# A change to a kernel

A Trainium2 kernel in raw Bass. Each change is traced through the code before it is run; then its result is given, and at the end why.

## The inputs

From the reference program:

~~~python
D_MODEL = 1024
BATCH = 1
SEQ = 512
DEPTH = 2
GRID_W = 64
D_MIX = D_MODEL
ATTN_WIDTH = D_MIX // 2
SSD_WIDTH = D_MIX - ATTN_WIDTH
HEAD_DIM = 64
N_Q_HEADS = ATTN_WIDTH // HEAD_DIM
N_KV_HEADS = 2
KV_WIDTH = N_KV_HEADS * HEAD_DIM
Q_BLOCK = 128
ROPE_THETA = 10000.0
ROPE_AXIS_DIM = HEAD_DIM // 2
SSD_HEAD_DIM = 64
SSD_HEADS = SSD_WIDTH // SSD_HEAD_DIM
SSD_GROUPS = 2
D_STATE = 128
D_CONV = 5
CONV_PAD = D_CONV // 2
CHUNK = 128
CONV_CH = SSD_WIDTH + 2 * SSD_GROUPS * D_STATE
DT_MIN = 0.001
DT_MAX = 0.1
D_IN_PROJ = ATTN_WIDTH + 2 * KV_WIDTH + SSD_WIDTH + CONV_CH + 2 * SSD_HEADS
D_FF = -(-8 * D_MODEL // (3 * 256)) * 256
EPS = 1e-6
CTX_LEN = 256
RMS_EPS = 1e-6
N_MOD = 6
SHORT_W = 3
HY_WIDTH = 512
HY_EMB = 33
HY_FF = 64
HY_FAST = 0.3
HY_SLOW = 1.5
HY_TARGET = 1e-2
HY_SHIFT = 0.05
ML_HEADS = 4
ML_HEAD_DIM = 128
ML_WIDTH = ML_HEADS * ML_HEAD_DIM
ML_CHUNK = 64
IN0_COLS = 3 * HY_WIDTH + 4 * ML_WIDTH + 4 * ML_HEADS
MLA_HEADS = 8
MLA_NOPE = 128
def setup_inputs(seed=0):
    out = dict(first_inputs(seed))
    for name, value in second_inputs(seed + 1).items():
        if name != "x":
            out[name + "_2"] = value
    return out
def setup_inputs(seed=0):
    import zlib
    import numpy as np
    out = dict(_drawn_inputs(seed))
    spreads = {}
    factors = {'q_norm_w': 8.0,
     'k_norm_w': 8.0,
     'conv_b': 3.528,
     'ssd_norm_w': 3.073,
     'norm_ffn_w': 3.036,
     'final_norm_w': 2.734,
     'ctx_2': 2.999,
     'ada_b_0_2': 2.719,
     'norm_mix_0_2': 8.0,
     'norm_ffn_0_2': 31.701,
     'hy_conv_b_2': 8.0,
     'hy_fb1_2': 8.0,
     'hy_fb2_2': 8.0,
     'hy_freq_2': 8.0,
     'ml_norm_g_2': 200.0,
     'ffn_conv_b_0_2': 49.492,
     'ada_b_1_2': 3.098,
     'norm_mix_1_2': 38.583,
     'norm_ffn_1_2': 48.178,
     'mla_q_norm_2': 47.778,
     'mla_kv_norm_2': 59.402,
     'ffn_conv_b_1_2': 64.0,
     'final_norm_2': 24.664,
     'ml_conv_w_2': 8.0,
     'ml_gate_b_2': 3.432}
    for name, (base, spread) in spreads.items():
        noise = np.random.default_rng([zlib.crc32(name.encode()), seed]).standard_normal(out[name].shape)
        drawn = base * np.exp(spread * noise) if base else spread * noise
        out[name] = jnp.asarray(drawn.astype(out[name].dtype))
    for name, factor in factors.items():
        out[name] = (out[name] * factor).astype(out[name].dtype)
    return out
~~~

## The kernel

This version passes the check below. Parts that the changes do not touch are left out, as marked.

~~~python
from contextlib import ExitStack, contextmanager
from itertools import count
import numpy as np
import concourse.bass as bass
from concourse import mybir
F32 = mybir.dt.float32
F32R = mybir.dt.float32r
ALU = mybir.AluOpType
ACT = mybir.ActivationFunctionType
AX = mybir.AxisListType
P = 128
D = 1024
KT = D // P
# ... lines 14 to 16 left out
LT = SEQ // P
FF = 2816
FT = FF // P
# ... lines 20 to 24 left out
SEGS = [(0, CTX), (CTX, SEQ)]
# ... lines 26 to 32 left out
    first = FIRST_SEMAPHORE
# ... lines 34 to 38 left out
class Chain:
    def __init__(self, eng, sem):
        self.eng, self.sem, self.n = eng, sem, 0
    def step(self, ins):
        self.n += 1
        ins.then_inc(self.sem, 1)
        self.eng.wait_ge(self.sem, self.n)
class Ring:
    def __init__(self, nc, ctx, tiles):
# ... lines 48 to 51 left out
        self.arrived = [ctx.enter_context(nc.semaphore("weights_arrived_even", num=100)),
                        ctx.enter_context(nc.semaphore("weights_arrived_odd", num=101))]
# ... lines 54 to 63 left out
    def high(self, act, n):
        if n < len(self.tiles):
            w = self.cols(n)
            act.wait_ge(self.arrived[n % 2], 16 * (n // 2 + 1))
            if n >= 2:
                act.wait_ge(self.product, n - 1)
            act.activation(self.hi[:, n % 2, 0:w], self.raw[:, n % 2, 0:w], ACT.Copy).then_inc(self.high_ready, 1)
# ... lines 71 to 76 left out
    def products(self, pe, n, outs, pairs, before=None):
# ... lines 78 to 89 left out
class Modulation:
    def __init__(self, nc, ctx, weights, out, place):
# ... lines 92 to 95 left out
        self.arrived = [ctx.enter_context(nc.semaphore("ada_even", num=105)),
                        ctx.enter_context(nc.semaphore("ada_odd", num=106))]
        self.used = ctx.enter_context(nc.semaphore("ada_used", num=107))
        self.ready = ctx.enter_context(nc.semaphore("conditions_ready", num=108))
        self.loads = self.computed = 0
        self.first = {}
# ... lines 102 to 108 left out
    def compute(self, dve):
# ... lines 110 to 113 left out
        if a < self.tiles:
# ... lines 115 to 119 left out
            dve.tensor_tensor_reduce(out=self.tile[:, a % 2], in0=self.tile[:, a % 2], in1=self.cond[:, 1], scale=1.0,
                                     scalar=0.0, op0=ALU.mult, op1=ALU.add,
                                     accum_out=self.out[:, a, 1:2]).then_inc(self.used, 1)
class ShiftRows:
# ... lines 124 to 140 left out
    def compute(self, dve):
        a, self.computed = self.computed, self.computed + 1
        if 0 <= a < self.n:
# ... lines 144 to 146 left out
            dve.tensor_tensor_reduce(out=self.prod[:], in0=self.tile[:, a % 2], in1=self.row[:], scale=1.0, scalar=0.0,
                                     op0=ALU.mult, op1=ALU.add, accum_out=self.cols[:, a:a + 1]).then_inc(used, 1)
# ... lines 149 to 186 left out
    def __init__(self, nc, K, R, place, M=None, mix=()):
        self.nc, self.K, self.R, self.place, self.M = nc, K, R, place, M
        self.mix = dict.fromkeys(mix)
        self.counts = dict.fromkeys(SIGNALS, 0)
        self.first = R.at
# ... lines 192 to 209 left out
    def slot(self, t, a, w):
        return self.banks[:, 2 * (t % 3):2 * (t % 3) + 2].rearrange("p b c -> p (b c)")[:, a:a + w]
# ... lines 212 to 252 left out
class Norm:
    def __init__(self, Z, segs, after):
        self.Z, self.segs, self.after = Z, segs, after
# ... lines 256 to 260 left out
        self.before = 0
    def use(self, tiles):
        self.before = tiles
    def sums(self, pe):
        Z, S = self.Z, self.Z.K["squares"][:, self.span]
# ... lines 266 to 277 left out
    def invert(self, dve):
# ... lines 279 to 281 left out
        dve.reciprocal(cols, cols).then_inc(Z.rstd_ready, 1)
# ... lines 283 to 319 left out
class Enter(Stage):
# ... lines 321 to 326 left out
    def scalar(self, act):
        Z, H, S = self.Z, self.H, self.Z.K["squares"]
# ... lines 329 to 339 left out
    def vector(self, dve):
        Z, H, S = self.Z, self.H, self.Z.K["squares"][:, self.span]
# ... lines 342 to 354 left out
class Residual(Stage):
# ... lines 356 to 359 left out
        self.scaled, self.H, self.squares, self.after, self.kept, self.ada = scaled, H, squares, after, kept, ada
        self.twice = twice
        self.first, self.t0 = Z.take_tiles(tiles)
# ... lines 363 to 379 left out
    def square(self, act, j):
        out = self.sq[:, j % 2] if j else self.total
        if self.twice:
            act.activation(out[:, 0:TOK], self.x[:, j], ACT.Square)
            return act.activation(out[:, TOK:TOK + SEQ], self.x[:, j, LAT], ACT.Square,
                                  scale=self.twice.weight[:, j:j + 1])
# ... lines 386 to 421 left out
    def vector(self, dve):
        Z, H = self.Z, self.H
        def follow(j):
# ... lines 425 to 430 left out
            if self.squares and j:
                S = self.total
# ... lines 433 to 466 left out
class Up(Stage):
    def __init__(self, Z, f0, H, hid, norm=None, h_base=None, conv=None, ada=False, rows=None):
        self.rows = rows
        self.Z, self.f0, self.H, self.hid, self.norm, self.h_base, self.conv, self.ada = Z, f0, H, hid, norm, h_base, conv, ada
        self.first, self.t0 = Z.take_tiles(2 * HALF)
# ... lines 472 to 539 left out
    def vector(self, dve):
        Z, K = self.Z, self.Z.K
        pieces = self.H.pieces
        def low(i):
            dve.wait_ge(Z.hidden_hi, self.hi0 + i + 1)
            dve.tensor_tensor(self.hid[1][:, i, 0:self.total], self.ht[:, i % 2, 0:self.total],
                              self.hid[0][:, i, 0:self.total].bitcast(F32), ALU.subtract).then_inc(Z.hidden_split, 1)
# ... lines 547 to 571 left out
        def convolved(i):
# ... lines 573 to 578 left out
            scale = lambda p: K["rstd"][:, self.H.tokens[p][0]:self.H.tokens[p][0] + self.H.tokens[p][1]]
# ... lines 580 to 645 left out
        self.first, self.t0 = Z.take_tiles(len(kinds))
# ... lines 647 to 719 left out
        Z, K, H = self.Z, self.Z.K, self.H
# ... lines 721 to 777 left out
class Twice:
# ... lines 779 to 785 left out
        self.after = after
# ... lines 787 to 789 left out
        self.before = tiles
# ... lines 791 to 808 left out
        act.activation(self.cols(6, 10), self.cols(6, 10), ACT.Sqrt, scale=1.0 / D,
                       bias=Z.K["eps"]).then_inc(Z.root_ready, 1)
    def invert(self, dve):
        Z = self.Z
        dve.wait_ge(Z.root_ready, self.root0 + 1)
        dve.reciprocal(self.cols(0, 6), self.cols(0, 6)).then_inc(Z.rstd_ready, 1)
# ... lines 815 to 819 left out
        dve.reciprocal(self.cols(6, 10), self.cols(6, 10)).then_inc(Z.fine_mean, 1)
# ... lines 821 to 885 left out
class Plain(Stage):
    def __init__(self, Z, tiles, rhs, form, high, low, rest=None, paired=None, also=None, after=None, home=None):
        self.also, self.after, self.home = also, after, home
        self.Z, self.n, self.rhs, self.form = Z, tiles, rhs, form
        self.pair, self.rest, self.paired = (high, low), rest, tiles if paired is None else paired
        self.first, self.t0 = Z.take_tiles(tiles)
# ... lines 892 to 903 left out
    def scalar(self, act):
# ... lines 905 to 907 left out
        for j in range(self.n):
# ... lines 909 to 912 left out
            if self.also and j == 8:
                act.wait_ge(Z.mix["values_in"], 16)
                act.activation(self.also.high[:], self.also.w[:], ACT.Copy).then_inc(Z.mix["values_hi"], 1)
# ... lines 916 to 932 left out
class Latents:
# ... lines 934 to 940 left out
        self.rows = Z.K["squares"]
# ... lines 942 to 955 left out
        Z, on = self.Z, self.Z.mix
# ... lines 957 to 973 left out
    def scalar(self, act, j):
        Z, on = self.Z, self.Z.mix
        if j < self.KV + self.Q:
            act.wait_ge(Z.drained, self.out0 + j + 1)
            if j >= self.KV:
                n = j - self.KV
                act.activation(self.q[0][:, n], self.tokens(j), ACT.Copy,
                               scale=self.q_gain[:, n:n + 1]).then_inc(on["q_hi"], 1)
# ... lines 982 to 999 left out
    def vector(self, dve, j):
        Z, on = self.Z, self.Z.mix
# ... lines 1002 to 1006 left out
        if j == 2:
            dve.wait_ge(on["latent_root"], 1)
            dve.reciprocal(self.kv_cols, self.kv_cols).then_inc(on["latent_inverted"], 1)
# ... lines 1010 to 1019 left out
        if j == 5:
            dve.wait_ge(on["latent_root"], 2)
            dve.reciprocal(self.q_cols, self.q_cols).then_inc(on["latent_inverted"], 1)
# ... lines 1023 to 1026 left out
        self.Z, self.w, self.high, self.low, self.source, self.after = Z, w, high, low, source, after
# ... lines 1028 to 1030 left out
class Values(Stage):
# ... lines 1032 to 1044 left out
        Z, on, H = self.Z, self.Z.mix, self.latents.kv
# ... lines 1046 to 1067 left out
    def scalar(self, act):
        on, W = self.Z.mix, self.weights
        def high(n):
            act.wait_ge(on["rope_turned"], n + 1)
            if n == 0:
                last = act.activation(self.keys_hi, self.keys, ACT.Copy)
            else:
                for m, r in enumerate(self.ROWS):
                    last = act.activation(self.stacked[r, 2 * n - 2 + m], self.queries[r, n - 1], ACT.Copy)
            last.then_inc(on["rope_hi"], 1)
# ... lines 1078 to 1084 left out
    def vector(self, dve):
        Z, on = self.Z, self.Z.mix
        chain = Chain(dve, on["rope_step"])
        def low(n):
            dve.wait_ge(on["rope_hi"], n + 1)
            if n == 0:
                dve.tensor_tensor(self.keys_lo, self.keys, self.keys_hi.bitcast(F32),
                                  ALU.subtract).then_inc(on["rope_lo"], 1)
                return
            for m, r in enumerate(self.ROWS):
                last = dve.tensor_tensor(self.stacked[self.ROWS[1 - m], 2 * n - 2 + m], self.queries[r, n - 1],
                                         self.stacked[r, 2 * n - 2 + m].bitcast(F32), ALU.subtract)
            last.then_inc(on["rope_lo"], 1)
# ... lines 1098 to 1107 left out
def attention(nc, K, heads, keys, scale, score_parts, values, vrows, out, probs_at, turned_at):
# ... lines 1109 to 1111 left out
    with ExitStack() as ctx:
        pr = nc.alloc_sbuf_tensor_at(unique("probs"), [P, 2, keys], F32, offset=probs_at)
        sm = nc.alloc_sbuf_tensor_at(unique("rows"), [P, 2, 4], F32, offset=probs_at + 2 * keys * ROW)
        pt = nc.alloc_sbuf_tensor_at(unique("probs_t"), [P, 2, kt, SEQ], F32, offset=turned_at)
        ps = ctx.enter_context(nc.psum_tensor(unique("scores"), [P, 2, nb, 512], F32))
        pT = ctx.enter_context(nc.psum_tensor(unique("turned"), [P, nb, 4, P], F32))
        po = ctx.enter_context(nc.psum_tensor(unique("mixed"), [P, 2, 512], F32))
        NQ = 4 * heads
        with stage(nc, "scores_ready", "max_ready", "exp_done", "probs_ready", "turned", "turned_copied",
# ... lines 1121 to 1190 left out
            def _(act):
                def copy(n):
# ... lines 1193 to 1197 left out
                    for b in range(nb):
                        c0, c1 = 4 * b, min(4 * b + 4, kt)
                        last = act.activation(pt[:, h % 2, c0:c1, q0:q0 + P], pT[:, b, 0:c1 - c0], ACT.Copy)
                    last.then_inc(turned_copied, 1)
                def high(h):
                    row = 64 * (h % 2) if vrows == 64 else 0
                    act.wait_ge(mixed_ready, h + 1)
                    act.activation(out(h)[0], po[row:row + vrows, h % 2], ACT.Copy).then_inc(mixed_hi, 1)
                for n in range(NQ):
# ... lines 1207 to 1211 left out
                    act.activation(dst, src, ACT.Exp, bias=sm[:, n % 2, 1:2], scale=scale[:, n % 4:n % 4 + 1],
                                   accum_out=sm[:, n % 2, 2:3]).then_inc(exp_done, 1)
                    if n:
                        copy(n - 1)
                    if n % 4 == 1 and n > 4:
                        high(n // 4 - 1)
                copy(NQ - 1)
                high(heads - 1)
# ... lines 1220 to 1225 left out
        at, n, s = min(due, key=lambda d: d[:2])
        due[due.index((at, n, s))] = (next(s, None), n, s)
IN_TILES = ["k", "q0", "q1", "q2", "q3", "v", "dt", "x0", "x1", "x2", "x3", "b0", "b1", "c0", "c1", "z0", "z1", "z2", "z3"]
# ... lines 1229 to 1241 stand in the diff
              "diag_exp": 8, "weights": 8, "scaled_c": 8, "y": 8, "skipped": 8, "gated": 4, "mix_squares": 4,
              "mix_sums": 1, "roots": 1, "inverses": 1, "spreads": 2, "finished": 4, "fine_hi": 4, "fine_lo": 4}
    def __init__(self, Z, c, layer, H, norm, h_base):
        self.Z, self.c, self.layer, self.H, self.norm, self.h_base = Z, c, layer, H, norm, h_base
        self.first, self.t0 = Z.take_tiles(len(IN_TILES))
        self.pace, self.lag, self.free = 1.2, 1.0, 22
        self.on = Z.mix
        norm.use(self.t0)
        at = [0]
        def buf(name, shape, dtype=F32, offset=None):
            size = int(np.prod(shape[1:])) * ROW
            if offset is None:
                offset = at[0]
                at[0] += -(-size // LINE) * LINE
            b = Z.buffer(name, shape, offset, dtype)
            b_at[name] = offset
            return b
# ... lines 1259 to 1262 left out
        self.att_lo = buf("attention_lo", [P, 4, SEQ], F32R)
        self.att_hi = buf("attention_hi", [P, 4, SEQ], F32R, b_at["qkv"] + SEQ * ROW)
# ... lines 1265 to 1269 left out
        self.S = buf("states", [P, 2, 3, SEQ])
        self.bt = buf("b_tokens", [P, 2, LT, P])
        self.sc = buf("bc_scores", [P, 2, LT, P])
# ... lines 1273 to 1280 stand in the diff
        self.sq4 = buf("first_squares", [P, 2, SEQ], F32, b_at["turned_tile"])
        self.rc = buf("head_scales", [P, 40])
        self.sm = buf("softmax_cols", [P, 4, 4])
# ... lines 1284 to 1303 left out
    def wait(self, eng, name, n):
        eng.wait_ge(self.on[name], self.COUNTS[name] * self.layer + n)
# ... lines 1306 to 1309 left out
    def bank(self, n):
        return self.Z.banks[:, n]
# ... lines 1312 to 1315 left out
    def ready(self, pe, k):
        if k < 4:
            self.wait(pe, "out_lo", 4 * k + 4)
# ... lines 1319 to 1338 left out
        Z, on, R = self.Z, self.on, self.Z.R
# ... lines 1340 to 1364 left out
        Z, on, R, c = self.Z, self.on, self.Z.R, self.c
# ... lines 1366 to 1392 left out
        Z, on, R, K = self.Z, self.on, self.Z.R, self.Z.K
# ... lines 1394 to 1433 left out
    def rope_scalar(self, act):
        Z, on, K = self.Z, self.on, self.Z.K
        pn = self.bank(7)
        for i in range(5):
# ... lines 1438 to 1442 left out
            if i == 0:
                yield -3.6
                self.wait(act, "head_sums", 1)
                act.activation(self.rc[:, 0:8], pn[:, 0:8], ACT.Sqrt, scale=1.0 / 64,
                               bias=K["eps"]).then_inc(on["k_root"], 1)
        yield 0.1
        self.wait(act, "head_sums", 5)
# ... lines 1450 to 1456 stand in the diff
            yield (-2.3, -1.95, -1.1, -0.1, 0.9)[i]
            self.wait(act, "roped", i + 1)
            t2 = self.t2[:, i % 2]
            if i:
                last = act.activation(self.att_hi[:, i - 1], t2, ACT.Copy)
            else:
                for m, r in enumerate(self.HEADS):
                    last = act.activation(self.keys_hi[r, m], t2[r], ACT.Copy)
            last.then_inc(self.on["pair_hi"], 1)
    def rope_tensor(self, pe):
        Z, on, K = self.Z, self.on, self.Z.K
        heads = K["ones64"].rearrange("p (h c) -> p h c", h=2)[:, :, 0]
        def swap(i):
            if i == 0:
                self.wait(pe, "k_normed", 1)
            else:
                pe.wait_ge(Z.evacuated, self.t0 + i + 1)
# ... lines 1474 to 1480 stand in the diff
            yield i - 5 + 1.2 + (0.2 if i == 0 else 0)
            self.wait(pe, "k_squared", i + 1)
            if i == 1:
# ... lines 1484 to 1488 left out
            if i == 0:
                yield -3.3
                self.wait(pe, "k_inverted", 1)
                for t in range(LT):
                    for m in range(2):
                        mm = pe.matmul(self.bank(BANK_TURNED)[64 * m:64 * m + 64, t * P:(t + 1) * P],
                                       self.rc[:, 2 * t + m:2 * t + m + 1].broadcast_to([P, 64]), K["ident"],
# ... lines 1496 to 1501 left out
        for t in range(LT):
            mm = pe.transpose(self.bank(BANK_OUT)[:, t * P:(t + 1) * P], self.qkv[:, 5, t * P:(t + 1) * P], K["ident"])
        mm.then_inc(on["v_turned"], 1)
    def rope_vector(self, dve):
        Z, on, K, c = self.Z, self.on, self.Z.K, self.c
        gain = [c("k_norm_w", self.layer), c("q_norm_w", self.layer)]
        step = self.chain(dve, "rope_step")
        def low(i):
            self.wait(dve, "pair_hi", i + 1)
            t2 = self.t2[:, i % 2]
            if i:
                last = dve.tensor_tensor(self.att_lo[:, i - 1], t2, self.att_hi[:, i - 1].bitcast(F32), ALU.subtract)
            else:
                zero = self.HEADS[1]
                dve.tensor_scalar(self.keys_lo[0][zero], K["rope_cos"][zero], 0.0, None, ALU.mult)
                for m, r in enumerate(self.HEADS):
                    last = dve.tensor_tensor(self.keys_lo[m][r], t2[r], self.keys_hi[r, m].bitcast(F32), ALU.subtract)
            last.then_inc(on["pair_lo"], 1)
        yield -5.4
# ... lines 1521 to 1526 stand in the diff
                                     ident[:, 64 + 32 * d:72 + 32 * d], ALU.add)
        step.step(last)
        for x in (self.keys_hi[:, 0], self.keys_hi[:, 1], self.keys_lo[1][:]):
            last = dve.tensor_scalar(x, K["rope_cos"], 0.0, None, ALU.mult)
        step.step(last)
        for i in range(5):
            x = self.qkv[:, i]
            if i == 0:
                yield -3.5
                self.wait(dve, "k_root", 1)
                dve.reciprocal(self.rc[:, 0:8], self.rc[:, 0:8]).then_inc(on["k_inverted"], 1)
                yield -3.1
                self.wait(dve, "k_spread", 1)
                dve.tensor_tensor(x, x, self.bank(BANK_TURNED), ALU.mult).then_inc(on["k_normed"], 1)
# ... lines 1541 to 1546 left out
            self.wait(dve, "swapped", i + 1)
            if i >= 2:
                self.wait(dve, "pair_lo", i - 1)
            if i:
                self.wait(dve, "k_squared", i + 1)
            step.step(dve.scalar_tensor_tensor(x, x, g, K["rope_cos"], ALU.mult, ALU.mult))
            step.step(dve.tensor_tensor(self.t2[:, i % 2], self.bank(BANK_SCORES + i % 2), K["rope_sin"], ALU.mult))
            t2 = self.t2[:, i % 2]
            dve.tensor_tensor(t2, x, t2, ALU.add).then_inc(on["roped"], 1)
            if i:
                low(i - 1)
        low(4)
        yield 0.6
        self.wait(dve, "q_root", 1)
        dve.reciprocal(self.rc[:, 8:40], self.rc[:, 8:40]).then_inc(on["q_inverted"], 1)
    def slot(self, n):
        n -= self.free
        if n < -2:
            return self.pace * (n + self.free) + self.lag + 0.5
        if n < 0:
            return self.head(0) + (-0.05, 0.1)[n + 2]
        if n < 8:
            return self.head(n) + 0.5
        return self.head(8) + 0.5 + self.pace * (n - 8)
    def beside(self, n):
        return self.free <= n < self.free + 8
    def follows(self, n, early, late):
        if self.beside(n):
            return self.head(n - self.free + 1) + late
# ... lines 1576 to 1581 stand in the diff
    def attention_tensor(self, pe):
        on, K = self.on, self.Z.K
        def scores(n):
            m, q = n // 8, slice((n // 2) % 4 * P, (n // 2) % 4 * P + P)
            if n >= 2:
                self.wait(pe, "exp", n - 1)
            else:
                self.wait(pe, "pair_lo", 5)
            out, hi, lo = self.bank(BANK_SCORES + n % 2), self.keys_hi[:, n % 2], self.keys_lo[n % 2][:]
            pe.matmul(out, self.att_hi[:, m, q], hi, start=True, stop=False)
            pe.matmul(out, self.att_hi[:, m, q], lo, start=False, stop=False)
            pe.matmul(out, self.att_lo[:, m, q], hi, start=False, stop=True).then_inc(on["scores"], 1)
        def turn(n):
            self.wait(pe, "exp", n + 1)
# ... lines 1596 to 1599 left out
            for t in range(LT):
                mm = pe.transpose(self.bank(BANK_TURNED)[:, t * P:(t + 1) * P], self.probs[:, n % 2, t * P:(t + 1) * P],
                                  K["ident"])
# ... lines 1603 to 1622 stand in the diff
        scores(1)
        for n in range(STEPS):
            yield self.slot(n)
            if n + 2 < STEPS:
                scores(n + 2)
# ... lines 1628 to 1640 stand in the diff
            self.wait(act, "max", n + 1)
# ... lines 1642 to 1648 stand in the diff
                self.wait(act, "mixed", n - 1)
            act.activation(self.pt[:, n % 2], self.bank(BANK_TURNED).rearrange("p (t c) -> p t c", t=LT),
# ... lines 1651 to 1659 stand in the diff
            exp(n)
        for n in range(STEPS):
            if self.beside(n):
                yield self.slot(n) + 0.4
                copy(n)
            yield self.follows(n, 0.3, 0.4)
            if n + 2 < STEPS:
                exp(n + 2)
# ... lines 1668 to 1679 stand in the diff
            s = self.sm[:, n % 4]
# ... lines 1681 to 1706 stand in the diff
            top(n)
        for n in range(STEPS):
# ... lines 1709 to 1725 stand in the diff
    def ssd_tensor(self, pe):
        Z, on, K = self.Z, self.on, self.Z.K
        yield 2.4
        pe.wait_ge(Z.evacuated, self.t0 + 7)
        self.wait(pe, "q_root", 1)
        o = self.bank(BANK_AUX)
        for t in range(LT):
            mm = pe.transpose(o[:, 16 * t:16 * t + 16], self.sq[0:16, t * P:(t + 1) * P], K["ident"][0:16, 0:16])
# ... lines 1734 to 1745 left out
        o = self.bank(BANK_AUX)
# ... lines 1747 to 1751 left out
        for t in range(LT):
# ... lines 1753 to 1756 left out
            for m in range(4):
                mm = pe.transpose(self.bank(BANK_AUX)[:, m * P:(m + 1) * P], self.conv[:, m, t * P:(t + 1) * P], K["ident"])
# ... lines 1759 to 1826 left out
        on, K = self.on, self.Z.K
# ... lines 1828 to 1848 left out
    def ssd_scalar(self, act):
        Z, on, K = self.Z, self.on, self.Z.K
# ... lines 1851 to 1853 left out
        act.activation(self.dta[:], self.dta[:], ACT.Exp, scale=-1.0).then_inc(on["dt_log"], 1)
# ... lines 1855 to 1863 left out
        act.activation(self.rows[0:64], self.bank(BANK_AUX)[0:64], ACT.Copy).then_inc(on["rows_hi"], 1)
# ... lines 1865 to 1874 left out
        for i in range(2):
            yield 22.25 + 0.5 * i
            self.wait(act, "aux_ready", 11 + i)
            act.activation(self.S[:, i, 2 * i], self.bank(BANK_AUX), ACT.Copy).then_inc(on["aux_free"], 1)
# ... lines 1879 to 1895 left out
        on, K = self.on, self.Z.K
# ... lines 1897 to 1911 left out
    def ssd_vector(self, dve):
        Z, on, K, c = self.Z, self.on, self.Z.K, self.c
        step = self.chain(dve, "dt_step")
# ... lines 1915 to 1944 left out
        for i in range(2, 6):
# ... lines 1946 to 1950 left out
            dve.tensor_tensor(at, at, self.bank(BANK_AUX), ALU.add).then_inc(on["aux_free"], 1)
# ... lines 1952 to 1978 left out
    def norm_vector(self, dve):
        on, c = self.on, self.c
# ... lines 1981 to 1987 left out
        dve.reciprocal(self.ncols[:], self.ncols[:]).then_inc(on["inverses"], 1)
# ... lines 1989 to 2001 left out
    def ssd_pool(self, pool):
        on, K = self.on, self.Z.K
        masks = K["masks"].unsqueeze(2).broadcast_to([P, 2, LT, P])
        def weighted(i):
            d, t = STATES[i]
            by = self.wdec[:, 0, t, 8 * d:8 * d + 8].unsqueeze(2).broadcast_to([P, 8, 64])
            if i == 0:
                self.wait(pool, "aux_free", 1)
                self.wait(pool, "roped", 5)
# ... lines 2011 to 2053 left out
class Gates:
# ... lines 2055 to 2068 left out
        Z, on = self.Z, self.Z.mix
# ... lines 2070 to 2076 left out
    def scalar(self, act, j):
        Z, on = self.Z, self.Z.mix
        if j == self.AT + 1:
            act.wait_ge(on["gates_abs"], 1)
            act.activation(self.u, self.u, ACT.Exp, scale=-1.0).then_inc(on["gates_exp"], 1)
            act.wait_ge(on["gates_exp"], 1)
            act.activation(self.u, self.u, ACT.Ln, bias=1.0).then_inc(on["gates_log"], 1)
        if j == self.AT + 8:
            act.wait_ge(on["gate_cols"], 1)
            act.activation(self.emcol, Z.spread_ps[:, 1, 0:384].rearrange("p (t r) -> p t r", t=6), ACT.Exp,
                           scale=-1.0).then_inc(on["gate_cols_copied"], 1)
    def scans(self, dve, out, d0, d1, op0, op1):
        for rows, a, e, start in ((slice(0, 32), 0, TOK, 0.0), (slice(32, 64), CTX - 1, None, 0.0),
                                  (slice(32, 64), TOK - 1, CTX - 1, out[32:64, 0:1])):
# ... lines 2091 to 2093 left out
        Z, on = self.Z, self.Z.mix
# ... lines 2095 to 2114 left out
class Cells(Stage):
# ... lines 2116 to 2120 left out
    RUNS = [(h, d) for h in range(4) for d in range(2)]
    STEPS = [(h, d, j) for h, d in RUNS for j in ((0, 1, 5, 4, 3, 2), (1, 0, 5, 4, 3, 2))[d]]
# ... lines 2123 to 2129 left out
        def buf(name, shape, dtype=F32):
            b = Z.buffer(name, shape, at[0], dtype)
            at[0] += -(-int(np.prod(shape[1:])) * ROW // LINE) * LINE
            return b
        self.S = buf("scores", [P, 6, TOK])
        self.Pw = buf("weights_st", [P, 2, TOK])
        self.Dc = buf("decays", [P, 2, TOK])
        self.vt = buf("v_tokens", [P, 6, 4, P + 1])
# ... lines 2138 to 2146 left out
    def bank(self, t):
        n = 2 * (t % 3)
        return self.Z.banks[:, n:n + 2]
# ... lines 2150 to 2178 left out
        Z, on, K, qk = self.Z, self.Z.mix, self.Z.K, self.qk
# ... lines 2180 to 2256 left out
    def scalar(self, act):
        Z, on, K = self.Z, self.Z.mix, self.Z.K
        Mb, S, Dc = self.Mb, self.S, self.Dc
# ... lines 2260 to 2267 left out
        def copy_scores(h, tile):
            for n in range(self.PER_HEAD * h, self.PER_HEAD * (h + 1)):
# ... lines 2270 to 2276 left out
                act.activation(S[:, j, a:a + w], self.bank(self.last - 2)[:, n % 2, 0:w], ACT.Copy,
                               scale=P ** -0.5).then_inc(on["cell_scores_copied"], 1)
# ... lines 2279 to 2317 left out
        act.activation(self.sq[:, 3], self.sq[:, 3], ACT.Sqrt, scale=1.0 / P, bias=K["eps"]).then_inc(on["cell_root"], 1)
    def ended(self, h):
        return 1 + 9 * (h + 1)
    def vector(self, dve):
        Z, on, K = self.Z, self.Z.mix, self.Z.K
        Mb, S, Dc, Pw, dn, vt, hy = self.Mb, self.S, self.Dc, self.Pw, self.dn, self.vt, self.hy
# ... lines 2324 to 2383 left out
        def inverse(n, heads):
            dve.wait_ge(on["cell_root"], n)
            dve.reciprocal(self.sq[:, heads], self.sq[:, heads]).then_inc(on["cell_inverse"], 1)
# ... lines 2387 to 2415 left out
def hyena(nc, K, c, hy, dram, mixed, high, low, base, end, early):
    HALVES_OF = [(0, CTX), (CTX, SEQ)]
    ORDER = [(1, 0), (1, 1), (0, 0)]
    with ExitStack() as ctx:
# ... lines 2420 to 2436 left out
        I = [sb("ctx_idft", [P, 2, 1, 2, P])]
# ... lines 2438 to 2447 left out
        u, r, first = (over(name, [64, TOK], ab_at + n * TOK * ROW)
                       for n, name in enumerate(("angle", "turns", "first_hidden")))
# ... lines 2450 to 2453 left out
        pt = ctx.enter_context(nc.psum_tensor(unique("hyena_ps"), [P, 4, 2, 512], F32))
        with stage(nc, "mlp_in", "decay_in", "inverse_in", "mlp_ready", "mlp_read", "angle_ready",
# ... lines 2456 to 2469 left out
            def _(pe):
# ... lines 2471 to 2475 left out
                def half(slot, p, seg, k, data, ready):
                    S = 1 + seg
# ... lines 2478 to 2534 left out
                def back(out, seg, m, k, data):
                    a, L2 = HALVES_OF[seg][0], HALVES_OF[seg][1] // 2
                    for p in range(2):
                        if k == 0:
                            pe.matmul(out[:, p * L2:(p + 1) * L2], turns_by[:, m],
                                      hy[:, 8 + m, a + p:a + p + 2 * L2 - 1:2], start=p == 0 or not seg, stop=False)
                        for q in range(2):
                            mm = pe.matmul(out[:, p * L2:(p + 1) * L2], data[:, p, q, m * P:(m + 1) * P],
                                           I[seg][:, q, k, p], start=False, stop=k == seg and q == 1 and (p == 1 or not seg))
                    return mm
# ... lines 2545 to 2558 left out
                for m in range(4):
                    back(long(m), 1, m, 1, cg[1]).then_inc(y_ready, 1)
# ... lines 2561 to 2567 left out
            def _(act):
# ... lines 2569 to 2571 left out
                def odds(n, slot):
# ... lines 2573 to 2575 left out
                    act.activation(odd[n % 2], pt[:, slot], ACT.Copy).then_inc(odd_copied, 1)
                sine(0, first[:])
                for m in range(4):
                    act.activation(turns_by[:, m], K["ident"], ACT.Copy,
                                   scale=c("hy_bias")[:, m:m + 1]).then_inc(bias_turned, 1)
# ... lines 2581 to 2585 left out
                act.activation(last_row[:, 1, 0:1], hid[:, CTX:CTX + 1], ACT.Copy,
                               scale=-1.0).then_inc(columns_ready, 1)
# ... lines 2588 to 2590 left out
                for m in range(4, 8):
                    act.activation(high[:, m - 4], mixed[:, m], ACT.Copy).then_inc(left_hi, 1)
# ... lines 2593 to 2595 left out
                for n, (seg, m) in enumerate(LEAVES):
                    act.wait_ge(left, n + 1)
                    act.activation(by_parity(high[:, 4 + m], seg), parts(made[n % 2], seg), ACT.Copy).then_inc(left_hi, 1)
            @block.vector
            def _(dve):
# ... lines 2601 to 2619 left out
                def combine(n, slot, out):
# ... lines 2621 to 2623 left out
                    dve.tensor_tensor(out[:, 1], pt[:, slot], odd[n % 2], ALU.subtract).then_inc(even_read, 1)
# ... lines 2625 to 2644 left out
                def rest(n):
                    seg, m = LEAVES[n]
                    dve.wait_ge(left_hi, 4 + n + 1)
                    dve.tensor_tensor(by_parity(low[0][:, m], seg), parts(made[n % 2], seg),
                                      by_parity(high[:, 4 + m], seg).bitcast(F32), ALU.subtract).then_inc(left_lo, 1)
# ... lines 2650 to 2684 left out
        self.nc, self.K = nc, K
# ... lines 2686 to 2688 left out
        first = 4 * TOK * ROW
# ... lines 2690 to 2692 left out
        self.vt = at("v_tokens", [P, 6, D], first)
# ... lines 2694 to 2718 left out
        own, both = form_of(SEGS[1:]), form_of(SEGS)
# ... lines 2720 to 2737 left out
ROW = 4
# ... lines 2739 to 2766 left out
    def line(self, nc, K, R, high, M=None, mix=()):
# ... lines 2768 to 2789 left out
BOTH = dict(tokens=SEGS, columns=WIDE, padded=PSEG, v=[1, 0], extra=2)
# ... lines 2791 to 2809 left out
        Z, K, ins, X = self.Z, self.Z.K, self.ins, self.X
# ... lines 2811 to 2840 left out
        Z.M.first[first] = self.n
# ... lines 2842 to 2866 left out
def build(nc, ins, places, out, stop=None):
    K = {"stop": stop}
    with ExitStack() as ctx:
        def sb(name, shape):
            return ctx.enter_context(nc.sbuf_tensor(name, shape, F32))
        K["x_at"] = (nc.sbuf_base + PHASE - 1) // PHASE * PHASE
        X = ctx.enter_context(nc.sbuf_tensor("x", [P, KT, TOK], F32, align_bytes=PHASE))
# ... lines 2874 to 2892 left out
        kept = nc.dram_tensor("x_kept", (P, KT, TOK), F32).ap()
# ... lines 2894 to 2900 left out
        high = 2 * KT * SEQ * ROW
# ... lines 2902 to 2912 left out
        for layer in range(2):
# ... lines 2914 to 2916 left out
            mixed = Residual(Z, KT, mix.operand, X, latent, H=H, squares=True, after=mix.ready)
# ... lines 2918 to 2960 left out
        def mixed_pairs(k):
            low = mixed_lo[:, k] if k < 4 else cells_lo[:, k - 4]
# ... lines 2963 to 2967 left out
        mixed = Residual(Z, KT, mixed_pairs, X, SEGS, vec(0, 2, BOTH["v"]), H=H, squares=True, kept=kept,
# ... lines 2969 to 2982 left out
        mixed = Residual(Z, KT, form_of(latent).operand(Hm), X, latent, vec(1, 2, [0]), H=H, squares=True, kept=kept,
# ... lines 2984 to 3006 left out
def constants():
# ... lines 3008 to 3020 left out
    inv = 10000.0 ** (-np.arange(0, 32, 2) / 32.0)
# ... lines 3022 to 3028 left out
    for seg, (_, L) in enumerate(SEGS):
# ... lines 3030 to 3036 left out
        S = L // (2 * P)
# ... lines 3038 to 3047 left out
def lay_out(i):
    a = constants()
    vec = {}
    on = on_partitions
# ... lines 3052 to 3054 left out
    for n in range(2):
# ... lines 3056 to 3074 left out
        if n == 1:
            rows = up.T.reshape(2, FT, P, D)
# ... lines 3077 to 3122 left out
def kernel(**inputs):
# ... lines 3124 to 3127 left out
    ins = {name: nc.dram_tensor(f"in_{name}", a.shape, F32, kind="ExternalInput").ap()
# ... lines 3129 to 3135 left out
~~~

## The check

Each version is built for the chip and then run in the instruction-level simulator with its race detector on. The run must end, and the outputs must be finite and agree with the reference within bounds. A version can fail by a data race, a semaphore race, a deadlock, NaN or inf, wrong values, a read of memory that it has not written, or a refusal by the build. The simulator fills memory that was never written with NaN and refuses most reads of bytes that still belong to an earlier tile.

## Change 1, to the kernel above

~~~diff
--- before.py
+++ after.py
@@ -1229,13 +1229,13 @@
 FIRST_CONV, FIRST_Z = IN_TILES.index("x0"), IN_TILES.index("z0")
 STEPS = 32
 STATES = [(0, 0), (1, 3), (0, 1), (1, 2), (0, 2), (1, 1)]
-BANK_SCORES, BANK_TURNED, BANK_OUT, BANK_BACK, BANK_AUX = 2, 4, 5, 6, 7
+BANK_SCORES, BANK_TURNED, BANK_OUT, BANK_AUX = 2, 4, 5, 7
 class FirstMix(Stage):
     HEADS = [slice(0, 64), slice(64, P)]
     COUNTS = {"k_squared": 5, "head_sums": 5, "k_root": 1, "k_inverted": 1, "k_spread": 1, "k_normed": 1, "q_root": 1,
-              "q_inverted": 1, "swapped": 5, "roped": 5, "rope_step": 15, "pair_hi": 5, "pair_lo": 5, "v_turned": 1, "v_copied": 1,
+              "q_inverted": 1, "swapped": 5, "roped": 5, "rope_step": 16, "pair_hi": 5, "pair_lo": 5, "v_turned": 1, "v_copied": 1,
               "scores": STEPS, "max": STEPS, "max_step": STEPS, "exp": STEPS, "turned": STEPS, "turned_copied": STEPS,
-              "mixed": STEPS, "sum_inverted": STEPS, "token_rows": STEPS, "out_turned": 16, "out_hi": 16, "out_lo": 16,
+              "mixed": STEPS, "sum_inverted": 16, "token_rows": 16, "out_hi": 16, "out_lo": 16,
               "pads": 1, "first_tap": 8, "tap": 24, "conv_done": 8, "conv_silu": 2, "z_silu": 1, "dt_abs": 1, "dt_turned": 1,
               "dt_log": 3, "dt_step": 3, "dt_ready": 1, "rows_hi": 1, "rows_lo": 1, "aux_ready": 16, "aux_free": 16,
               "state_weights": 6, "state_scaled": 4, "decays": 8, "decayed": 8, "masked": 8, "diag": 8,
@@ -1273,8 +1273,9 @@
         self.rows = buf("sum_rows", [P, SEQ], F32R)
         self.probs = buf("probs", [P, 2, SEQ])
         self.pt = buf("probs_t", [P, 2, LT, P])
-        self.vt = buf("v_tokens", [P, LT, P])
-        self.ot = buf("out_tokens", [P, 4, P])
+        self.vt = buf("v_tokens", [P, LT, 3 * 64])
+        self.ot = buf("out_rows", [P, 2, P])
+        self.inv = buf("inverse_sums", [P, 2, P])
         self.t2 = buf("turned_tile", [P, 2, SEQ])
         self.sq = buf("head_squares", [P, SEQ])
         self.xw = buf("x_weighted", [P, 3, SEQ], F32, b_at["turned_tile"])
@@ -1450,7 +1451,8 @@
         act.activation(self.rc[:, 8:40], pn[:, 8:40], ACT.Sqrt, scale=1.0, bias=K["eps64"]).then_inc(on["q_root"], 1)
         yield 0.6
         self.wait(act, "v_turned", 1)
-        act.activation(self.vt[:], self.bank(BANK_OUT).rearrange("p (t c) -> p t c", t=LT),
+        act.activation(self.vt[:].rearrange("p t (n c) -> p t n c", n=3)[:, :, 0:3:2],
+                       self.bank(BANK_OUT).rearrange("p (t n c) -> p t n c", t=LT, n=2),
                        ACT.Copy).then_inc(on["v_copied"], 1)
     def pairs_scalar(self, act):
         for i in range(5):
@@ -1474,7 +1476,7 @@
             if i >= 2:
                 self.wait(pe, "roped", i - 1)
             if i == 0:
-                self.wait(pe, "rope_step", 4)
+                self.wait(pe, "rope_step", 5)
             pe.matmul(self.bank(BANK_SCORES + i % 2), self.swaps[:, min(i, 1)], self.qkv[:, i], start=True,
                       stop=True).then_inc(on["swapped"], 1)
         for i in range(5):
@@ -1521,6 +1523,7 @@
         for n in range(2):
             step.step(dve.tensor_scalar(self.swaps[:, n], K["swap"], gain[n], None, ALU.mult))
         step.step(dve.memset(K["eps64"], 64 * EPS))
+        step.step(dve.memset(self.vt[:, :, 64:P], 1.0))
         ident = K["ident"]
         for d in range(2):
             last = dve.tensor_tensor(self.sel[:, 8 * d:8 * d + 8], ident[:, 32 * d:32 * d + 8],
@@ -1576,6 +1579,8 @@
         if self.free - 2 <= n < self.free:
             return self.head(0) + late - (0.28, 0)[n - self.free + 2]
         return self.slot(n) + early
+    def out(self, p):
+        return self.bank(BANK_OUT + p % 2)[:, 0:2 * P].rearrange("p (m c) -> p m c", m=2)
     def scale(self, n):
         col = 8 + 8 * (n // 8) + 2 * ((n // 2) % 4) + n % 2
         return self.rc[:, col:col + 1]
@@ -1603,20 +1608,15 @@
             mm.then_inc(on["turned"], 1)
         def mix(n):
             self.wait(pe, "turned_copied", n + 1)
-            if n:
-                self.wait(pe, "token_rows", n)
-            else:
+            p, m = n // 2, n % 2
+            if n == 0:
                 self.wait(pe, "v_copied", 1)
-            r, o = 64 * (n % 2), self.bank(BANK_OUT)[:, 0:64]
+            if m == 0 and p >= 2:
+                self.wait(pe, "token_rows", p - 1)
+            o = self.out(p)[:, m]
             for t in range(LT):
-                mm = pe.matmul(o, self.pt[:, n % 2, t], self.vt[:, t, r:r + 64], start=t == 0, stop=t == LT - 1)
+                mm = pe.matmul(o, self.vt[:, t, 64 * m:64 * m + P], self.pt[:, m, t], start=t == 0, stop=t == LT - 1)
             mm.then_inc(on["mixed"], 1)
-        def back(p):
-            self.wait(pe, "token_rows", 2 * p + 2)
-            if p:
-                self.wait(pe, "out_lo", p)
-            pe.transpose(self.bank(BANK_BACK)[:, 0:P], self.ot[:, p % 4],
-                         K["ident"]).then_inc(on["out_turned"], 1)
         yield 1.1
         scores(0)
         yield 1.2
@@ -1628,13 +1628,8 @@
             turn(n)
             if n:
                 mix(n - 1)
-            if n % 2 and n >= 5:
-                back((n - 5) // 2)
         yield self.slot(STEPS)
         mix(STEPS - 1)
-        for p in range((STEPS - 1 - 5) // 2 + 1, STEPS // 2):
-            yield self.slot(STEPS) + 0.5 + 0.3 * (p - STEPS // 2 + 2)
-            back(p)
     def attention_scalar(self, act):
         on = self.on
         def exp(n):
@@ -1642,7 +1637,7 @@
             if n >= 2:
                 self.wait(act, "turned", n - 1)
             act.activation(self.probs[:, n % 2], self.bank(BANK_SCORES + n % 2), ACT.Exp, bias=self.sm[:, n % 4, 1:2],
-                           scale=self.scale(n), accum_out=self.sm[:, n % 4, 2:3]).then_inc(on["exp"], 1)
+                           scale=self.scale(n)).then_inc(on["exp"], 1)
         def copy(n):
             self.wait(act, "turned", n + 1)
             if n >= 2:
@@ -1651,9 +1646,8 @@
                            ACT.Copy).then_inc(on["turned_copied"], 1)
         def high(p):
             m, qt = p // 4, p % 4
-            self.wait(act, "out_turned", p + 1)
-            act.activation(self.att_hi[:, m, qt * P:(qt + 1) * P],
-                           self.bank(BANK_BACK)[:, 0:P],
+            self.wait(act, "token_rows", p + 1)
+            act.activation(self.att_hi[:, m, qt * P:(qt + 1) * P], self.ot[:, p % 2],
                            ACT.Copy).then_inc(on["out_hi"], 1)
         for n in range(2):
             yield 1.3 + 0.1 * n
@@ -1668,12 +1662,11 @@
             if not self.beside(n):
                 yield self.slot(n) + (0.2 if n == self.free - 2 else 0.4)
                 copy(n)
-            if n % 2 and n >= 5:
+            if n % 2 and n >= 3:
                 yield self.follows(n, 0.6, 0.42)
-                high((n - 5) // 2)
-        for p in range((STEPS - 1 - 5) // 2 + 1, STEPS // 2):
-            yield self.slot(STEPS) + 0.65 + 0.3 * (p - STEPS // 2 + 2)
-            high(p)
+                high((n - 3) // 2)
+        yield self.slot(STEPS) + 0.65
+        high(STEPS // 2 - 1)
     def attention_vector(self, dve):
         on = self.on
         def top(n):
@@ -1681,26 +1674,24 @@
             self.wait(dve, "scores", n + 1)
             if n == 0:
                 self.wait(dve, "q_inverted", 1)
-            if n >= 4:
-                self.wait(dve, "token_rows", n - 3)
             dve.tensor_reduce(s[:, 0:1], self.bank(BANK_SCORES + n % 2), AX.X, ALU.max).then_inc(on["max_step"], 1)
             self.wait(dve, "max_step", n + 1)
             dve.tensor_scalar(s[:, 1:2], s[:, 0:1], self.scale(n), -1.0, ALU.mult, ALU.mult).then_inc(on["max"], 1)
-        def rows(n):
-            s, p = self.sm[:, n % 4], n // 2
-            self.wait(dve, "mixed", n + 1)
-            dve.reciprocal(s[:, 3:4], s[:, 2:3]).then_inc(on["sum_inverted"], 1)
-            self.wait(dve, "sum_inverted", n + 1)
-            if p >= 4:
-                self.wait(dve, "out_turned", p - 3)
-            dve.tensor_scalar(self.ot[:, p % 4, 64 * (n % 2):64 * (n % 2) + 64],
-                              self.bank(BANK_OUT)[:, 0:64], s[:, 3:4], None,
-                              ALU.mult).then_inc(on["token_rows"], 1)
+        def rows(p):
+            o, inv, out = self.out(p), self.inv[:, p % 2], self.ot[:, p % 2]
+            first, second = self.HEADS
+            self.wait(dve, "mixed", 2 * p + 2)
+            dve.reciprocal(inv[first], o[second, 0])
+            dve.reciprocal(inv[second], o[first, 1]).then_inc(on["sum_inverted"], 1)
+            self.wait(dve, "sum_inverted", p + 1)
+            if p >= 2:
+                self.wait(dve, "out_hi", p - 1)
+            dve.tensor_tensor(out[first], o[first, 0], inv[first], ALU.mult)
+            dve.tensor_tensor(out[second], o[second, 1], inv[second], ALU.mult).then_inc(on["token_rows"], 1)
         def low(p):
             m, qt = p // 4, p % 4
             self.wait(dve, "out_hi", p + 1)
-            dve.tensor_tensor(self.att_lo[:, m, qt * P:(qt + 1) * P],
-                              self.bank(BANK_BACK)[:, 0:P],
+            dve.tensor_tensor(self.att_lo[:, m, qt * P:(qt + 1) * P], self.ot[:, p % 2],
                               self.att_hi[:, m, qt * P:(qt + 1) * P].bitcast(F32), ALU.subtract).then_inc(on["out_lo"], 1)
         for n in range(2):
             yield 1.3 + 0.1 * n
@@ -1709,17 +1700,16 @@
             yield self.follows(n, 0.2, 0.3)
             if n + 2 < STEPS:
                 top(n + 2)
-            if n:
+            if n and n % 2 == 0:
                 yield self.follows(n, 0.35, 0.35)
-                rows(n - 1)
-            if n % 2 and n >= 5:
+                rows(n // 2 - 1)
+            if n % 2 and n >= 3:
                 yield self.follows(n, 0.7, 0.55)
-                low((n - 5) // 2)
+                low((n - 3) // 2)
         yield self.slot(STEPS) + 0.3
-        rows(STEPS - 1)
-        for p in range((STEPS - 1 - 5) // 2 + 1, STEPS // 2):
-            yield self.slot(STEPS) + 0.75 + 0.3 * (p - STEPS // 2 + 2)
-            low(p)
+        rows(STEPS // 2 - 1)
+        yield self.slot(STEPS) + 0.75
+        low(STEPS // 2 - 1)
     def aux_room(self, pe, u):
         if u:
             self.wait(pe, "aux_free", u)
~~~

### Trace

1. The hunks in order.
 - Names and counts: `BANK_BACK` (6) goes. `rope_step` 15→16, `sum_inverted` and `token_rows` 32→16, `out_turned` goes.
 - Buffers: `vt` becomes [P,4,192], `ot` becomes [P,2,128], and `inv` [P,2,128] is new.
 - ACT copy of the turned values into `vt`: now a strided destination.
 - PE `swap(0)`: `rope_step` 4→5.
 - DVE prologue: a memset of `vt[:, :, 64:P]` to 1.
 - New `out(p)`: bank 5 or 6, columns 0:256.
 - PE `mix`: operands exchanged. `back` and its calls go.
 - ACT: `exp` loses `accum_out`; `high` reads `ot`, two steps sooner.
 - DVE: `top` loses its wait; `rows` runs per pair; `low` reads `ot`.

2. Counts. The DVE prologue steps twice for `swaps`, once for `eps64`, once for the memset, once for `sel` and once for the zeroed keys, which makes 6. The five tiles step twice each, giving 10, so the total is 16 as declared. The old sum was 5 + 10 = 15. The old threshold 4 meant "through `sel`", and with the memset in front `sel` is step 5, so `self.wait(pe, "rope_step", 5)` keeps the meaning. `token_rows` and `sum_inverted` rise once per `rows(p)`, p = 0..15, which is 16. `mixed` still rises 32 times. The layer offset `COUNTS[name] * self.layer` stays right.

3. Layout of `vt`. A row has three 64-column blocks, and `[:, :, 0:3:2]` selects blocks 0 and 2. The source bank gives 4×2×64 and the destination 4×2×64, so shapes agree. Columns 64:128 receive ones. For m=0 the stationary slice 0:128 is [v0 | ones], for m=1 the slice 64:192 is [ones | v1]. Every byte has a writer.

4. Does the PE read the ones before they land? The memset is step 4 and `swap(0)` waits for 5 earlier in the PE's stream. The value halves are covered by `v_copied` at n == 0. The ACT write follows `v_turned`, which the PE raises after `swap(0)`, so even an address-range view of the strided write is ordered after the memset. Closed.

5. The product. `matmul(o, vt slice, pt[:, m, t])` contracts 128 key tokens and gives 128 rows by 128 queries. For m=0 rows 0:64 are head 0's numerator and rows 64:128 the sum. For m=1 the halves are exchanged. `n % 2 == m`, so the `pt` slot is the one `copy(n)` filled. Output rows match the old feature order after `back` (columns 64·(n%2) of `ot`, then turned). Two groups share a bank: m=0 ends at t=3 before m=1 starts, and by the Trainium skill's PSUM page a starting matmul clears bits and not data, so region m=0 survives.

6. Bank reuse. mix(0), mix(1) use bank 5; mix(2), mix(3) bank 6; mix(4) returns to bank 5 and waits `token_rows` ≥ 1, raised by the last of `rows(0)`'s reads. Middle: mix(20), p=10, waits 9, i.e. `rows(8)`, the last reader of bank 5. Last: p=15 waits 14, `rows(13)`, bank 6. mix(2p+1) needs no wait because the DVE touches the bank only after `mixed` ≥ 2p+2. No collision inside attention. The first use of bank 5 follows the ACT copy through `v_copied`. Bank 6's earlier users are left out. Its first write moves from `back(0)` at slot 5 to mix(2) at slot 3.

7. The removed `back` also made the PE wait for the last `token_rows`. Can the next stage write bank 5 or 6 while `rows(14)` or `rows(15)` reads? `ready` waits `out_lo` ≥ 4k+4, so k=3 waits 16, and `out_lo` 16 follows all rows. A tile's first products can start after `out_lo` ≥ 4. A `latent` tile is 512 wide, and `slot` starts at bank 0, 2 or 4, so with offset 0 it does not reach bank 5. The second tile follows k=3 of the first. Closed as far as printed; the offset itself is left out.

8. `rows(p)`. `reciprocal(inv[first], o[second, 0])` reads PSUM partitions 64–127 and writes SBUF partitions 0–63: 64 lanes starting on a quadrant, one input. The second goes the other way from o[first, 1]. Each `tensor_tensor` has one PSUM and one SBUF input on the same partitions, so the limit of one PSUM tensor input holds. The same-engine read of `inv` is covered: the second reciprocal increments and `wait(dve, "sum_inverted", p + 1)` stands before the use. The first reciprocal precedes it in the strict FIFO.

9. `ot` slots. `rows(2)` rewrites slot 0 after `out_hi` ≥ 1, i.e. `high(0)`; `low(0)` ran at n=3, and the wait of `rows(2)` on `sum_inverted` ≥ 3 at n=6 covers it, since the DVE reciprocal that raises it comes after `low(0)`. `rows(15)` waits 14, `high(13)`, and `low(13)`, which ran at n=29, is covered by its wait on `sum_inverted` ≥ 16 in the same way. `high(p)` waits `token_rows` p+1. `low(p)` waits `out_hi` p+1, which also covers the DVE's own write of `ot`.

10. Does `high(p)` overwrite queries still in use? Columns (p//4, p%4) are read by scores 2p and 2p+1, both before mix(2p+1) on the PE, and `token_rows` p+1 follows it. The same holds for `att_lo`.

11. `top(n)` lost `token_rows` n-3. Slot n%4 was read by exp(n-4). `top(n)` waits `scores` n+1, and scores(n) waits `exp` n-1, so exp(n-2) is done. The sum column has no reader now. Closed.

12. Deadlock. At n=3 the ACT's `high(0)` waits `rows(0)`, issued by the DVE at n=2, which needs mix(1), issued by the PE at slot 2. `low(0)` needs `high(0)`, no cycle. `rows(p)` at 2p+2 needs `high(p-2)` at 2p-1, three steps earlier. Around n=20, 21: `rows(9)` at head(0)+0.07, `high(9)` at head(0)+0.42, `low(9)` at head(0)+0.55, in order. End: n=31 does 14, the tail does 15 for `high` and `low`; `rows(14)` at n=30, `rows(15)` in the tail. All sixteen are covered.

13. Space. `vt` grows 1024 bytes, `ot` shrinks 1024, `inv` adds 1024: net +1024. The total cannot be formed. `xw` (6144) still spans `t2` plus `sq` (4096 + 2048), since both shift together.

14. The memset writes the `vt` region at -5.4, far earlier than before. Is another stage still reading those bytes? The neighbouring writes of `swaps` and the keys come equally early; who holds the `vt` bytes then is left out. This stays open as a residual risk.

15. Weighing. Counts, layout, slots, banks and order close. The riskiest new access is the two-bank output read by `rows` against mix(2p+4), closed by `self.wait(pe, "token_rows", p - 1)`. What remains is the early memset's bytes and bank 6's earlier users, both unseen. The forecast is a pass.

Verdict before the run: it passes the check (chance of passing: 82 in 100).

### Result

The version passed the check. It also gave the right result on a Trainium2 chip.

## Why change 1 passed

A near version failed with a data race:

~~~text
PsumBankConflict: PSUM bank conflict (core 0): PE WRITE(banks_136) and the earlier DVE READ(banks_136) both use PSUM bank 5, partitions 0-31, and nothing orders them: the earlier instruction is DVE instruction #89 and engine PE is only synchronized with DVE instructions through #86.
Prior Instruction I-11695 : DVE TensorTensor wait:S[sum_inverted]>=1 out=[dt.float32@out_rows_20_72_set:[[256, 64], [1, 128]]] in=[dt.float32@banks_136_set+2560:[[4096, 64], [1, 128]], dt.float32@inverse_sums_21_73_set:[[256, 64], [1, 128]]] op=AluOpType.mult 
[cut]
~~~

From that version to this one:

~~~diff
--- before.py
+++ after.py
@@ -1581,5 +1581,5 @@
         return self.slot(n) + early
     def out(self, p):
-        return self.bank(BANK_OUT).rearrange("p (n m c) -> p n m c", n=2, m=2)[:, p % 2]
+        return self.bank(BANK_OUT + p % 2)[:, 0:2 * P].rearrange("p (m c) -> p m c", m=2)
     def scale(self, n):
         col = 8 + 8 * (n // 8) + 2 * ((n // 2) % 4) + n % 2
~~~

The place most easily broken is the output bank shared by the PE and the DVE. `mix` for p = 1 has no `token_rows` wait, because the guard is `if m == 0 and p >= 2:`. So mix(2) may write while `rows(0)` still reads.

That is safe only because `self.bank(BANK_OUT + p % 2)[:, 0:2 * P]` puts p = 1 in bank 6 while `rows(0)` reads bank 5. From p = 2 on, `self.wait(pe, "token_rows", p - 1)` proves that `rows(p - 2)`, the last reader of that bank, is done.

The near version split one bank, `[:, p % 2]` of `self.bank(BANK_OUT)`, so the columns were disjoint but the bank was the same. Its message names a DVE TensorTensor with `wait:S[sum_inverted]>=1` reading `banks_136_set+2560` on 64 partitions. As 5 · 512 = 2560, that is `o[first, 0]` of bank 5 in `rows(0)`. The PE write is likely mix(2), since the message does not print its instruction. PE order reached only DVE #86, and the read is #89.

The deciding rule comes from the message and from the Trainium skill's PSUM page: PSUM must be guarded by bank and quadrant, and different columns do not help. The near version's behaviour on a chip is not run.

The trace in hindsight. The forecast was right. Step 6 decided it: it gave bank 5 or 6 by p % 2 and checked the waits at p = 2, 10 and 15, which recount correctly (thresholds 1, 9 and 14). It says mix(2) and mix(3) use bank 6, the fact that the near version lacks. The totals 16 for `rope_step`, `token_rows` and `sum_inverted` and the net 1024 bytes also recount. 

Step 7 rested partly on a left-out tile offset and on an assumed order of the second tile. Steps 6 and 14 left open bank 6's earlier users and the holder of the `vt` bytes at the early memset. The pass with the race detector settles these for the simulator; the chip run adds only a right result.

To carry over. When an output is double-buffered in PSUM and the writer's wait is relaxed to the reader two turns back, check that the two slots lie in different banks or quadrants and not merely in different columns of one bank.
